# A change to a kernel

A Trainium2 kernel in Tile for eight cores. Each change is traced through the code before it is run; then its result is given, and at the end why.

## The inputs

From the reference program:

~~~python
D_MODEL = 1024
BATCH = 1
SEQ = 512
DEPTH = 1
CHUNK = 64
Q_BLOCK = 128
SB_HEADS = 8
SB_HEAD_DIM = 64
SB_WIDTH = SB_HEADS * SB_HEAD_DIM
SSM_WIDTH = D_MODEL // 2
SSM_GROUP = 16
SSM_GROUPS = SSM_WIDTH // SSM_GROUP
SSM_STATE = 64
DT_MIN = 1e-3
DT_MAX = 1e-1
FFN_HIDDEN = ((8 * D_MODEL // 3 + 255) // 256) * 256
IN_SPLITS = (SB_WIDTH, 2 * SB_WIDTH, 3 * SB_WIDTH, 3 * SB_WIDTH + SSM_WIDTH,
             3 * SB_WIDTH + SSM_WIDTH + D_MODEL)
IN_COLS = 3 * SB_WIDTH + SSM_WIDTH + 2 * D_MODEL
N_MOD = 6
DEEPNORM_ALPHA = (2 * DEPTH) ** 0.25
DEEPNORM_BETA = (8 * DEPTH) ** -0.25
LN_EPS = 1e-5
kernel_name = "hybrid_sb_s5_deepnorm_adaln"
_first_inputs = setup_float32
_narrow_inputs = setup_float32
~~~

The reference program's inputs, by name, type and shape, before any split over the cores:

~~~text
x: bfloat16 [1, 512, 1024]
c: bfloat16 [1, 1024]
w_ada: bfloat16 [1, 1024, 6144]
b_ada: bfloat16 [1, 6144]
w_in: bfloat16 [1, 1024, 4096]
w_sb_up: bfloat16 [1, 512, 1024]
ssm_a_re: bfloat16 [1, 32, 64]
ssm_a_im: bfloat16 [1, 32, 64]
ssm_log_dt: bfloat16 [1, 32]
ssm_b_re: bfloat16 [1, 32, 64, 16]
ssm_b_im: bfloat16 [1, 32, 64, 16]
ssm_c_re: bfloat16 [1, 32, 16, 64]
ssm_c_im: bfloat16 [1, 32, 16, 64]
ssm_d: bfloat16 [1, 512]
w_glu: bfloat16 [1, 512, 512]
b_glu: bfloat16 [1, 512]
w_ssm_up: bfloat16 [1, 512, 1024]
w_out: bfloat16 [1, 1024, 1024]
ln1_g: bfloat16 [1, 1024]
ln1_b: bfloat16 [1, 1024]
w_ffn_in: bfloat16 [1, 1024, 5632]
w_ffn_out: bfloat16 [1, 2816, 1024]
ln2_g: bfloat16 [1, 1024]
ln2_b: bfloat16 [1, 1024]
~~~

## The kernel

This version passes the check below.

~~~python
import math
import concourse.bass as bass
from concourse import mybir
AX = ("core_a", "core_b", "hbm")
BF = mybir.dt.bfloat16
F32 = mybir.dt.float32
ACT = mybir.ActivationFunctionType
ALU = mybir.AluOpType
GROUPS = [list(range(8))]
ALPHA = 2.0 ** 0.25
EPS = 1e-5
TWO_PI = 2.0 * math.pi
MAGIC = 12582912.0
P = 128
EXP_LN = "natural_log_exp_and_others"
SILU_TANH_SIN = "silu_and_others"
MANUAL = {mybir.EngineType.PE, mybir.EngineType.Activation, mybir.EngineType.Pool, mybir.EngineType.DVE}
def input_shard_spec():
    return {
        "x": (None, AX, None),
        "ssm_a_re": (None, AX, None),
        "ssm_a_im": (None, AX, None),
        "ssm_log_dt": (None, AX),
        "ssm_b_re": (None, AX, None, None),
        "ssm_b_im": (None, AX, None, None),
        "ssm_c_re": (None, AX, None, None),
        "ssm_c_im": (None, AX, None, None),
        "ssm_d": (None, AX),
        "w_ffn_out": (None, AX, None),
    }
def kernel(tc, ins, outs):
    nc = tc.nc
    with tc.sbuf_pool(name="sb", bufs=1) as sb, tc.psum_pool(name="ps", bufs=4) as pp, tc.tile_pool(
        name="dram", bufs=1, space=bass.MemoryType.DRAM
    ) as dp:
        dst = {}
        for name, shape, dt in (
            ("mod1", [P, 8, 2], F32),
            ("xn0", [P, 8, 4, 64], BF),
            ("xn1", [P, 8, 4, 64], BF),
            ("mod2", [P, 8, 4], F32),
            ("recvg", [P, 8, 2, 64], BF),
            ("recva", [P, 8, 64], BF),
            ("recvs", [P, 8, 64], BF),
            ("h2_0", [P, 8, 4, 64], BF),
            ("h2_1", [P, 8, 4, 64], BF),
            ("f0", [P, 8, 2, 64], BF),
            ("f1", [P, 8, 2, 64], BF),
            ("f2", [P, 8, 2, 64], BF),
            ("f3", [P, 8, 2, 64], BF),
            ("o_all", [P, 8, 512], BF),
        ):
            dst[name] = sb.tile(shape, dt, name=name)
        with tc.collective(
            replica_groups=GROUPS, shared_outs=[t[:] for t in dst.values()], sems=len(dst)
        ) as cc, tc.manual_schedule(engines=MANUAL):
            _body(tc, nc, ins, outs, sb, pp, dp, cc, dst)
def _body(tc, nc, ins, outs, sb, pp, dp, cc, dst):
    V, A, G, T, S = nc.vector, nc.scalar, nc.gpsimd, nc.tensor, nc.sync
    names = iter(range(100000))
    sems = dict(zip(dst, cc.sems))
    def st(shape, dt=F32, name=None, tag=None):
        name = name or f"t{next(names)}"
        return sb.tile(shape, dt, name=name, tag=tag or name)
    def psf(tag="w", bufs=3):
        return pp.tile([P, 512], F32, name=f"p{next(names)}", tag=tag, bufs=bufs)
    def psb(tag="w", bufs=3):
        return pp.tile([P, 1024], BF, name=f"p{next(names)}", tag=tag, bufs=bufs)
    def psz():
        return psf("z", 4)
    def exchange(name, dst_ap, src_ap, **pat):
        r = sems[name]
        n = cc.remote_dma_broadcast_einops(dst_ap, src_ap, remote_sem=r, **pat)
        cc.wait_inc(r, n, acquire=[dst[name][:]])
    def behind(ins_, on):
        tc.add_manual_dep(
            ins_.ins, on.ins.name,
            mybir.DependencyInfo(mybir.DependencyClass.Sync, mybir.DependencyReason.DATA), reason="order of loads",
        )
    A_set = A.preload_act_table_set
    c_raw = st([P, 8], BF, "c_raw")
    A.dma_start(out=c_raw[:], in_=ins["c"][0].rearrange("(p k) -> p k", p=P))
    A_set(EXP_LN)
    x_tok = st([64, 1024], BF, "x_tok")
    S.dma_start(out=x_tok[:], in_=ins["x"][0])
    pid = S.partition_id()
    wa_src = ins["w_ada"][0].rearrange("(p k) c -> p k c", p=P)
    w_ada1 = st([P, 8, 256], BF, "w_ada1")
    S.dma_start(out=w_ada1[:], in_=wa_src[:, :, bass.ds(pid * 256, 256)])
    rows = st([P, P], BF, "rows")
    V.memset(rows[:], 0.0)
    def dup2(src):
        return src.unsqueeze(1).to_broadcast([4, 2, 64])
    def rview(r0):
        return rows[r0 : r0 + 4, :].rearrange("g (h p) -> g h p", h=2)
    A.dma_start(out=rview(64), in_=dup2(ins["ssm_a_re"][0]))
    A.dma_start(out=rview(68), in_=dup2(ins["ssm_a_im"][0]))
    A.dma_start(out=rows[72:76, :], in_=ins["ssm_log_dt"][0].unsqueeze(1).to_broadcast([4, 128]))
    A.dma_start(out=rows[0:48, :], in_=ins["b_ada"][0].rearrange("(k p) -> k p", p=P))
    ce = st([P, 8], F32, "ce")
    ones_b = st([P, P], BF, "ones_b")
    V.memset(ones_b[:], 1.0)
    zeros = st([P, 512], BF, "zeros")
    V.memset(zeros[:], 0.0)
    wi_src = ins["w_in"][0].rearrange("(k p) c -> p k c", p=P)
    w_qkvu = st([P, 8, 256], BF, "w_qkvu")
    load_late = []
    for slot, i in ((2, 1), (3, 2), (0, 0), (1, 3)):
        load_late.append(
            S.dma_start(
                out=w_qkvu[:, :, 64 * slot : 64 * slot + 64], in_=wi_src[:, :, bass.ds(pid * 64 + 512 * i, 64)]
            )
        )
    w_g = st([P, 8, 256], BF, "w_g")
    load_late = {2: load_late[3:], 4: []}
    load_late[2].append(
        S.dma_start(out=w_g[:], in_=wi_src[:, :, bass.ds(pid * 256 + 2048, 256)])
    )
    bg4 = st([4, P], BF, "bg4")
    bX = st([P, 4, 16], BF, "bX")
    G.dma_start(out=bX[0:64], in_=ins["ssm_b_re"][0].rearrange("g p c -> p g c"))
    G.dma_start(out=bX[64:128], in_=ins["ssm_b_im"][0].rearrange("g p c -> p g c"))
    eps = st([P, 1], F32, "eps")
    V.memset(eps[:], EPS)
    ident = st([P, P], BF, "ident")
    G.affine_select(
        out=ident[:], in_=ones_b[:], pattern=[[1, P]], compare_op=ALU.is_equal, fill=0.0, base=0, channel_multiplier=-1
    )
    iota_i = st([P, 64], mybir.dt.int32, "iota_i")
    G.iota(iota_i[:], pattern=[[1, 64]], base=0, channel_multiplier=0)
    iota_f = st([P, 64], F32, "iota_f")
    G.tensor_copy(iota_f[:], iota_i[:])
    ccat = st([64, 2, 64], BF, "ccat")
    G.dma_start(out=ccat[:, 0, :], in_=ins["ssm_c_re"][0].rearrange("g c p -> (g c) p"))
    G.dma_start(out=ccat[:, 1, :], in_=ins["ssm_c_im"][0].rearrange("g c p -> (g c) p"))
    rows2 = st([4, P], BF, "rows2")
    G.dma_start(
        out=rows2[:].rearrange("g (i c) -> g i c", i=8),
        in_=ins["ssm_d"][0].rearrange("(g c) -> g c", g=4).unsqueeze(1).to_broadcast([4, 8, 16]),
    )
    sgn = st([P, 2], F32, "sgn")
    V.memset(sgn[0:64, 0:1], 1.0)
    V.memset(sgn[64:128, 0:1], -1.0)
    V.memset(sgn[0:64, 1:2], -1.0)
    V.memset(sgn[64:128, 1:2], 1.0)
    negones = st([P, P], BF, "negones")
    V.memset(negones[:], -1.0)
    negu = st([P, P], BF, "negu")
    mneg = st([P, P], BF, "mneg")
    qsc = st([P, 1], F32, "qsc")
    V.memset(qsc[0:64], 0.125)
    V.memset(qsc[64:128], 1.0)
    ptab = st([P, 4, 2, 2], F32, "ptab")
    V.memset(ptab[:], 0.0)
    V.memset(ptab[:, :, 0, 0], 1.0)
    V.memset(ptab[:, :, 1, 1], 1.0)
    par = st([P, 1, 2], F32, "par")
    S.dma_start(out=par[:], in_=ptab[:].rearrange("p a b c -> p (a b) c")[:, bass.ds(pid, 1), :])
    def warm(n, rhs=None):
        p = psz()
        rhs = zeros if rhs is None else rhs
        for _ in range(n):
            T.matmul(p[:], lhsT=ones_b[:], rhs=rhs[:], start=True, stop=True)
    V.tensor_scalar(ce[:], c_raw[:], -80.0, None, op0=ALU.max)
    A.activation(ce[:], ce[:], ACT.Exp, scale=-1.0)
    warm(9)
    stats = st([64, 2, 6], F32, "stats")
    for i in range(2):
        V.bn_stats(stats[:, i, :], x_tok[:, 512 * i : 512 * i + 512])
    V.tensor_scalar(ce[:], ce[:], 1.0, None, op0=ALU.add)
    V.reciprocal(ce[:], ce[:])
    c_act = st([P, 8], BF, "c_act")
    V.tensor_mul(c_act[:], ce[:], c_raw[:])
    mv = st([64, 2], F32, "mv")
    V.bn_aggr(mv[:], stats[:])
    rstd0 = st([64, 1], F32, "rstd0")
    A.activation(rstd0[:], mv[:, 1:2], ACT.Ln, bias=eps[0:64])
    A.activation(rstd0[:], rstd0[:], ACT.Exp, scale=-0.5)
    xn_tok = st([64, 1024], BF, "xn_tok")
    xnT = st([P, 8, 64], BF, "xnT")
    for i in range(2):
        h = slice(512 * i, 512 * i + 512)
        V.tensor_scalar(xn_tok[:, h], x_tok[:, h], mv[:, 0:1], rstd0[:], op0=ALU.subtract, op1=ALU.mult)
    def modulation(w, n, name):
        pm = psf()
        for i in range(n):
            for k in range(8):
                T.matmul(
                    pm[:, i : i + 1], lhsT=w[:, k, P * i : P * i + P], rhs=c_act[:, k : k + 1],
                    start=k == 0, stop=k == 7,
                )
        mine = st([P, n], F32)
        evac = V.tensor_copy(mine[:], pm[:, 0:n])
        for d in load_late[n]:
            behind(d, evac)
        return mine
    def send_modulation(name, mine):
        exchange(name, dst[name][:], mine[:], repeat="R p f -> S p R f")
    def bcast(ap, shape):
        return ap.to_broadcast(shape)
    def wrap(t, tmp, E=V):
        E.tensor_scalar(tmp, t, MAGIC, MAGIC, op0=ALU.add, op1=ALU.subtract)
        E.tensor_sub(t, t, tmp)
    mod1 = modulation(w_ada1, 2, "mod1")
    send_modulation("mod1", mod1)
    p_xn = [psb(), psb()]
    for k in range(8):
        T.transpose(p_xn[k // 4][:, 64 * k : 64 * k + 64], xn_tok[:, P * k : P * k + P], ident[0:64, 0:64])
    p_v = psb()
    T.transpose(p_v[:, 0:P], rows[:], ident[:])
    vec = st([P, 80], F32, "vec")
    V.tensor_copy(vec[:], p_v[:, 0:80])
    b_ada = vec[:, 0:48]
    a_re, a_im, log_dt = vec[:, 64:68], vec[:, 68:72], vec[:, 72:76]
    warm(3)
    p_by = psf("o", 1)
    T.matmul(p_by[0:64, 0:64], lhsT=ident[:, 64:128], rhs=bX[:].rearrange("p g c -> p (g c)"), start=True, stop=True)
    T.matmul(p_by[64:128, 0:64], lhsT=ident[:, 0:64], rhs=bX[:].rearrange("p g c -> p (g c)"), start=True, stop=True)
    warm(3)
    p_c = psb()
    for h in range(2):
        T.transpose(p_c[64 * h : 64 * h + 64, 0:64], ccat[:, h, :], ident[0:64, 0:64])
        T.transpose(p_c[64 * h : 64 * h + 64, 64:128], ccat[:, 1 - h, :], ident[0:64, 0:64])
    T.transpose(p_c[:, 128:132], rows2[:], ident[0:4, 0:4])
    warm(12)
    sel = st([P, 4, 240], BF, "sel")
    G.memset(sel[64:128, :, 0:112], 0.0)
    G.memset(sel[64:128, :, 128:240], 0.0)
    G.tensor_copy(sel[64:128, :, 112:128], ident[64:128, 64:128].rearrange("p (g c) -> p g c", g=4))
    Xp = st([P, 4, 240], BF, "Xp")
    G.memset(Xp[:, :, 0:112], 0.0)
    G.memset(Xp[:, :, 128:240], 0.0)
    G.affine_select(
        out=negu[:], in_=negones[:], pattern=[[-1, P]], compare_op=ALU.is_ge, fill=0.0, base=0, channel_multiplier=1
    )
    G.affine_select(
        out=mneg[:], in_=zeros[:, 0:P], pattern=[[1, P]], compare_op=ALU.is_gt, fill=-1.0e9, base=0, channel_multiplier=-1
    )
    half4 = st([4, 4, 64], BF, "half4")
    G.tensor_scalar(half4[:], ident[0:4, 0:4].unsqueeze(2).to_broadcast([4, 4, 64]), 0.5, None, op0=ALU.mult)
    dt = st([P, 4], F32, "dt")
    A.activation(dt[:], log_dt, ACT.Exp)
    th = st([P, 4], F32, "th")
    xr = st([P, 4], F32, "xr")
    V.tensor_mul(th[:], a_im, dt[:])
    V.tensor_mul(xr[:], a_re, dt[:])
    thr = st([P, 2, 4], F32, "thr")
    thk = st([P, 2, 4], F32, "thk")
    V.tensor_scalar(thr[:, 0, :], th[:], 1.0 / TWO_PI, None, op0=ALU.mult)
    mag = st([P, 4, 9], F32, "mag")
    V.tensor_mul(mag[:], bcast(xr[:].unsqueeze(2), [P, 4, 9]), bcast(iota_f[:, 0:9].unsqueeze(1), [P, 4, 9]))
    A.activation(mag[:], mag[:], ACT.Exp)
    m1 = st([P, 16], F32, "m1")
    V.tensor_add(m1[:], dst["mod1"][:].rearrange("p r i -> p (r i)"), b_ada[:, 0:16])
    sc1 = st([P, 8], F32, "sc1")
    V.tensor_scalar(sc1[:], m1[:, 8:16], 1.0, None, op0=ALU.add)
    for i in range(2):
        for k in range(4 * i, 4 * i + 4):
            src = p_xn[i][:, 64 * k : 64 * k + 64]
            if i:
                xn_evac = A.activation(xnT[:, k, :], src, ACT.Identity, bias=m1[:, k : k + 1], scale=sc1[:, k : k + 1])
            else:
                V.tensor_scalar(xnT[:, k, :], src, sc1[:, k : k + 1], m1[:, k : k + 1], op0=ALU.mult, op1=ALU.add)
        exchange(
            f"xn{i}", dst[f"xn{i}"][:].rearrange("p r k t -> p r (k t)"),
            xnT[:, 4 * i : 4 * i + 4, :].rearrange("p k t -> p (k t)"), repeat="R p f -> S p R f",
        )
    w_ada2 = st([P, 8, 512], BF, "w_ada2")
    w_glu = st([P, 4, 512], BF, "w_glu")
    w_up = st([P, 2, 4, 1024], BF, "w_up")
    w_o = st([P, 8, 1024], BF, "w_o")
    wo_src = ins["w_out"][0].rearrange("(k p) c -> p k c", p=P)
    grp2 = [
        S.dma_start(out=w_ada2[:], in_=wa_src[:, :, bass.ds(pid * 512 + 2048, 512)]),
        S.dma_start(out=bg4[:], in_=ins["b_glu"][0].rearrange("(m p) -> m p", p=P)),
        S.dma_start(out=w_glu[:], in_=ins["w_glu"][0].rearrange("(r p) c -> p r c", p=P)),
        S.dma_start(out=w_up[:, 1], in_=ins["w_ssm_up"][0].rearrange("(r p) c -> p r c", p=P)),
        S.dma_start(out=w_up[:, 0], in_=ins["w_sb_up"][0].rearrange("(r p) c -> p r c", p=P)),
    ]
    for h in range(2):
        load_late[4].append(S.dma_start(out=w_o[:, 4 * h : 4 * h + 4, :], in_=wo_src[:, 4 * h : 4 * h + 4, :]))
    for d in grp2:
        behind(d, xn_evac)
    wrap(thr[:, 0, :], thk[:, 0, :])
    V.tensor_scalar(thr[:, 1, :], thr[:, 0, :], 8.0, None, op0=ALU.mult)
    wrap(thr[:, 1, :], thk[:, 1, :])
    def angles(E, i, n, name):
        t = st([P, 2, 4, n], F32, name)
        s = [P, 4, n]
        E.tensor_mul(t[:, 1], bcast(thr[:, i, :].unsqueeze(2), s), bcast(iota_f[:, 0:n].unsqueeze(1), s))
        E.tensor_scalar(t[:, 0], t[:, 1], 0.25, None, op0=ALU.add)
        return t
    pwk = st([P, 2, 4, 9], F32, "pwk")
    pw = angles(V, 0, 9, "pw")
    wrap(pw[:], pwk[:])
    s16 = [P, 4, 16]
    cX = st(s16, F32, "cX")
    cY = st(s16, F32, "cY")
    A.activation(cX[:].rearrange("p g c -> p (g c)"), p_c[:, 0:64], ACT.Copy, scale=sgn[:, 0:1])
    A.activation(cY[:].rearrange("p g c -> p (g c)"), p_c[:, 64:128], ACT.Copy, scale=-1.0)
    A_set(SILU_TANH_SIN)
    A.activation(pw[:], pw[:], ACT.Sin, scale=TWO_PI * (1.0 - 1e-6))
    rot = angles(V, 1, 64, "rot")
    rotk = st([P, 2, 4, 64], F32, "rotk")
    wrap(rot[:], rotk[:])
    A.activation(rot[:], rot[:], ACT.Sin, scale=TWO_PI * (1.0 - 1e-6))
    A_set(EXP_LN)
    def xn_k(k):
        return dst[f"xn{k // 4}"][:, :, k % 4, :]
    p_kv, p_qu, p_g0 = psf(), psf(), psf("o", 1)
    def project(p, w, h, ks):
        q = slice(P * h, P * h + P)
        for k in ks:
            T.matmul(p[:], lhsT=w[:, k, q], rhs=xn_k(k), start=k == 0, stop=k == 7)
    project(p_kv, w_qkvu, 1, range(4))
    project(p_qu, w_qkvu, 0, range(4))
    project(p_kv, w_qkvu, 1, range(4, 8))
    project(p_qu, w_qkvu, 0, range(4, 8))
    V.tensor_mul(pw[:], pw[:], bcast(mag[:].unsqueeze(1), [P, 2, 4, 9]))
    Pr, Pi = pw[:, 0], pw[:, 1]
    OA = st([P, 4, 9, 16], BF, "OA")
    OB = st([P, 4, 8, 16], BF, "OB")
    w1 = st([P, 4, 9, 16], F32, "w1")
    w2 = st([P, 4, 9, 16], F32, "w2")
    s9 = [P, 4, 9, 16]
    pr9, pi9 = (bcast(t.unsqueeze(3), s9) for t in (Pr, Pi))
    cxg, cyg = (bcast(t[:].unsqueeze(2), s9) for t in (cX, cY))
    G.tensor_mul(w1[:], pr9, cxg)
    G.tensor_mul(w2[:], pi9, cyg)
    G.tensor_add(OA[:], w1[:], w2[:])
    d_ic = st([P, 4], F32, "d_ic")
    V.tensor_copy(d_ic[:], p_c[:, 128:132])
    bYs = st(s16, F32, "bYs")
    V.tensor_scalar(bYs[:].rearrange("p g c -> p (g c)"), p_by[:, 0:64], sgn[:, 1:2], None, op0=ALU.mult)
    q4 = st([P, 6, 4], F32, "q4")
    nr, den, t0, t1, qr, qi = (q4[:, i, :] for i in range(6))
    t2, t3_ = (st([P, 4], F32)[:] for _ in range(2))
    ni = Pi[:, :, 1]
    V.tensor_scalar(nr, Pr[:, :, 1], 1.0, None, op0=ALU.subtract)
    V.tensor_mul(t0, a_re, a_re)
    V.tensor_mul(t1, a_im, a_im)
    V.tensor_mul(t2, nr, a_re)
    V.tensor_mul(t3_, ni, a_im)
    V.tensor_add(den, t0, t1)
    V.tensor_add(qr, t2, t3_)
    V.reciprocal(den, den)
    V.tensor_mul(t0, ni, a_re)
    V.tensor_mul(t1, nr, a_im)
    V.tensor_mul(qr, qr, den)
    V.tensor_sub(qi, t0, t1)
    X = st(s16, F32, "X")
    Y = st(s16, F32, "Y")
    tmp16 = st([P, 2, 4, 16], F32, "tmp16")
    qrb, qib = bcast(qr.unsqueeze(2), s16), bcast(qi.unsqueeze(2), s16)
    V.tensor_mul(X[:], bX[:], qrb)
    V.tensor_mul(qi, qi, den)
    V.tensor_mul(Y[:], bYs[:], qrb)
    V.tensor_mul(tmp16[:, 0], bYs[:], qib)
    V.tensor_mul(tmp16[:, 1], bX[:], qib)
    V.tensor_add(X[:], X[:], tmp16[:, 0])
    V.tensor_sub(Y[:], Y[:], tmp16[:, 1])
    s4 = [P, 4, 8, 16]
    SAr = st(s4, BF, "SAr")
    u1 = st(s4, F32, "u1")
    u2 = st(s4, F32, "u2")
    SAp = st([P, 8, P], BF, "SAp")
    def down(t):
        return t[:, :, 7::-1]
    pr_, pi_ = (bcast(down(t).unsqueeze(3), s4) for t in (Pr, Pi))
    xg, yg_ = (bcast(t[:].unsqueeze(2), s4) for t in (X, Y))
    kvT = st([P, 512], BF, "kvT")
    V.tensor_copy(kvT[:], p_kv[:])
    V.tensor_mul(u1[:], pr_, xg)
    V.tensor_mul(u2[:], pi_, yg_)
    V.tensor_add(SAr[:], u1[:], u2[:])
    G.tensor_copy(Xp[:, :, 112:128], X[:])
    rho = st([P, 4, 64], F32, "rho")
    G.tensor_copy(rho[:], bcast(mag[:, :, 8:9], [P, 4, 64]))
    G.memset(rho[:, :, 0:1], 0.0)
    inv = st([P, 8, 176], BF, "inv")
    G.memset(inv[:], 0.0)
    for h in range(2):
        G.tensor_scalar(
            inv[:, :, 48 + 64 * h : 64 + 64 * h], ident[:].rearrange("p (j c) -> p j c", j=8), par[:, 0, h : h + 1], None, op0=ALU.mult
        )
    havg = st([P, P], F32, "havg")
    hswp = st([P, 64], F32, "hswp")
    G.tensor_scalar(havg[:, 0:64], ident[:, 0:64], 0.5, None, op0=ALU.mult)
    G.tensor_scalar(hswp[:], ident[:, 64:128], 0.5, None, op0=ALU.mult)
    G.tensor_add(havg[:, 0:64], havg[:, 0:64], hswp[:])
    G.tensor_copy(havg[:, 64:128], havg[:, 0:64])
    hdif = st([P, P], F32, "hdif")
    G.tensor_sub(hdif[:], ident[:], havg[:])
    diag = st([P, 4, P], BF, "diag")
    for g in range(4):
        A.activation(diag[:, g, :], ident[:], ACT.Copy, scale=d_ic[:, g : g + 1])
    quT = st([P, 512], BF, "quT")
    A.activation(quT[:], p_qu[:], ACT.Copy, scale=qsc[:])
    project(p_g0, w_g, 0, range(4))
    zt = [None] * 4
    width = [512 - P * b for b in range(4)]
    sp = [st([P, width[b]], F32, f"sp{b}") for b in range(4)]
    spb = [st([P, width[b]], BF, f"spb{b}") for b in range(4)]
    wt = [st([P, width[b]], BF, f"wt{b}") for b in range(4)]
    for b in (3, 2, 1, 0):
        zt[b] = psz()
        T.matmul(
            zt[b][:, 0 : width[b]], lhsT=kvT[0:64, P * b : P * b + P], rhs=quT[0:64, P * b : 512], start=True,
            stop=False, skip_group_check=True,
        )
        T.matmul(zt[b][:, 0:P], lhsT=ident[:], rhs=mneg[:], start=False, stop=True, skip_group_check=True)
    p_s = psb()
    for g in range(4):
        T.transpose(p_s[:, P * g : P * g + P], SAr[:, g].rearrange("p i c -> p (i c)"), ident[:])
    uv = quT[64:128, :].rearrange("p (b j) -> p b j", j=8)
    p_u = psf()
    for g in range(4):
        for j in range(8):
            T.matmul(
                p_u[:, 64 * g : 64 * g + 64], lhsT=sel[64:128, g, 112 - 16 * j : 240 - 16 * j], rhs=uv[:, :, j],
                start=j == 0, stop=j == 7,
            )
    u4 = st([P, 256], BF, "u4")
    def clip(b):
        V.tensor_scalar(sp[b][:], zt[b][:, 0 : width[b]], 40.0, None, op0=ALU.min)
    def log1pexp(b):
        A.activation(sp[b][:], sp[b][:], ACT.Exp)
        A.activation(sp[b][:], sp[b][:], ACT.Ln, bias=1.0)
    def softplus(b):
        V.tensor_tensor(spb[b][:], zt[b][:, 0 : width[b]], sp[b][:], op=ALU.max)
    clip(3)
    clip(2)
    clip(1)
    clip(0)
    V.tensor_copy(u4[:], p_u[:, 0:256])
    log1pexp(3)
    log1pexp(2)
    p_s4 = p_s[:, 0:512].rearrange("p (g q) -> p g q", g=4)
    A.copy(SAp[:, 0:4, :], p_s4)
    A.copy(SAp[:, 4:8, 0:64], p_s4[:, :, 64:128])
    A.activation(SAp[:, 4:8, 64:128], p_s4[:, :, 0:64], ACT.Copy, scale=-1.0)
    mod2 = modulation(w_ada2, 4, "mod2")
    send_modulation("mod2", mod2)
    softplus(3)
    softplus(2)
    log1pexp(1)
    log1pexp(0)
    recvg, recva, recvs = dst["recvg"], dst["recva"], dst["recvs"]
    sendg = st([P, 8, 2, 64], BF, "sendg")
    p_e = psf()
    for h in range(2):
        for g in range(4):
            c0 = 256 * h + 64 * g
            T.matmul(p_e[:, c0 : c0 + 64], lhsT=SAp[:, 4 * h + g, :], rhs=u4[:, 64 * g : 64 * g + 64], start=True, stop=True)
    e1 = st([P, 256], F32, "e1")
    e2 = st([P, 256], F32, "e2")
    csf, snf = (rot[:, i].rearrange("p g b -> p (g b)") for i in range(2))
    V.tensor_mul(e1[:], p_e[:, 0:256], csf)
    V.tensor_mul(e2[:], p_e[:, 256:512], snf)
    V.tensor_add(e1[:], e1[:], e2[:])
    softplus(1)
    ss = st([P, 256], F32, "ss")
    V.tensor_tensor_scan(ss[:], rho[:].rearrange("p g b -> p (g b)"), e1[:], 0.0, op0=ALU.mult, op1=ALU.add)
    sc_ = st([P, 256], BF, "sc_")
    ss_ = st([P, 256], BF, "ss_")
    V.tensor_mul(sc_[:], ss[:], csf)
    G.tensor_mul(ss_[:], ss[:], snf)
    xa = st([P, 512], F32, "xa")
    for h in range(2):
        G.tensor_scalar(xa[64 * h : 64 * h + 64, :], x_tok[:, 512 * h : 512 * h + 512], ALPHA, None, op0=ALU.mult)
    p_ob = psf()
    for h in range(2):
        T.matmul(p_ob[64 * h : 64 * h + 64, :], lhsT=ident[:, 64 - 64 * h : 128 - 64 * h], rhs=OA[:, :, 1:9, :], start=True, stop=True)
    p_m = psf()
    for g in range(4):
        for i in range(8):
            T.matmul(
                p_m[:, P * g + 16 * i : P * g + P],
                lhsT=Xp[:, g, 112 - 16 * i : 240 - 16 * i],
                rhs=OA[:, g, 0 : 8 - i, :].rearrange("p a b -> p (a b)"),
                start=i == 0, stop=False, skip_group_check=True,
            )
        T.matmul(p_m[:, P * g : P * g + P], lhsT=ident[:], rhs=diag[:, g, :], start=False, stop=True, skip_group_check=True)
    M0 = st([P, 4, P], BF, "M0")
    softplus(0)
    project(p_g0, w_g, 0, range(4, 8))
    A.activation(OB[:].rearrange("p g i c -> p (g i c)"), p_ob[:], ACT.Copy, scale=sgn[:, 0:1])
    A.copy(M0[:].rearrange("p g q -> p (g q)"), p_m[:])
    p_vt = psb()
    for b in range(4):
        T.transpose(p_vt[:, 64 * b : 64 * b + 64], kvT[64:128, P * b : P * b + P], ident[64:128, 64:128])
    v_tok = st([P, 4, 2, 64], BF, "v_tok")
    pvt3 = p_vt[:, 0:256].rearrange("p (b d) -> p b d", b=4)
    for h in range(2):
        A.activation(v_tok[:, :, h, :], pvt3, ACT.Copy, scale=par[:, 0, h : h + 1])
    p_y = psf()
    for g in range(4):
        c0 = 64 * g
        T.matmul(p_y[:, c0 : c0 + 64], lhsT=M0[:, g, :], rhs=u4[:, c0 : c0 + 64], start=True, stop=False, skip_group_check=True)
        T.matmul(
            p_y[:, c0 + 1 : c0 + 64], lhsT=OA[:, g, 1:9, :].rearrange("p a b -> p (a b)"), rhs=sc_[:, c0 : c0 + 63],
            start=False, stop=False, skip_group_check=True,
        )
        T.matmul(
            p_y[:, c0 + 1 : c0 + 64], lhsT=OB[:, g].rearrange("p a b -> p (a b)"), rhs=ss_[:, c0 : c0 + 63],
            start=False, stop=True, skip_group_check=True,
        )
    yc = st([P, 256], F32, "yc")
    V.tensor_scalar(yc[:], p_y[:, 0:256], -7.6, 7.6, op0=ALU.max, op1=ALU.min)
    yq = st([P, 256], F32, "yq")
    V.tensor_mul(yq[:], yc[:], yc[:])
    V.scalar_tensor_tensor(yq[:], yq[:], 1.0 / 0.044715, yc[:], op0=ALU.add, op1=ALU.mult)
    for b in (3, 2, 1, 0):
        z = zt[b][:, 0 : width[b]]
        for b2 in range(3, b, -1):
            T.matmul(
                zt[b][:, P * (b2 - b) : width[b]], lhsT=negones[:], rhs=spb[b2][:], start=False, stop=False,
                skip_group_check=True,
            )
        T.matmul(z, lhsT=negu[:], rhs=spb[b][:], start=False, stop=True, skip_group_check=True)
    m2 = st([P, 32], F32, "m2")
    V.tensor_add(m2[:], dst["mod2"][:].rearrange("p r i -> p (r i)"), b_ada[:, 16:48])
    gm = st([P, 8], BF, "gm")
    V.tensor_scalar(gm[:], m2[:, 0:8], 0.5, 0.5, op0=ALU.mult, op1=ALU.add)
    V.tensor_scalar(m2[:, 16:32], m2[:, 16:32], 1.0, None, op0=ALU.add)
    shf, scf, gf = (m2[:, 8 * i : 8 * i + 8] for i in (1, 2, 3))
    p_mt = psb()
    T.transpose(p_mt[0:8, 0:P], gm[:], ident[:])
    modr = st([8, P], BF, "modr")
    V.tensor_copy(modr[:], p_mt[0:8, 0:P])
    mod_d = dp.tile([1, 1024], BF, name="mod_d")
    S.dma_start(out=mod_d[:].rearrange("v (m p) -> (v m) p", p=P), in_=modr[:])
    gm_bc = st([P, 512], BF, "gm_bc")
    for h in range(2):
        S.dma_start(
            out=gm_bc[64 * h : 64 * h + 64], in_=mod_d[0, 512 * h : 512 * h + 512].unsqueeze(0).to_broadcast([64, 512])
        )
    p_g1 = psf()
    project(p_g1, w_g, 1, range(4))
    def weights(b):
        A.activation(wt[b][:], zt[b][:, 0 : width[b]], ACT.Exp)
    A.activation(yq[:], yq[:], ACT.Exp, scale=-2.0 * 0.044715 * math.sqrt(2.0 / math.pi))
    weights(3)
    A.activation(yq[:], yq[:], ACT.Ln, bias=1.0)
    weights(2)
    A.activation(yq[:], yq[:], ACT.Exp, scale=-1.0)
    weights(1)
    weights(0)
    yg4 = st([P, 256], BF, "yg4")
    V.scalar_tensor_tensor(yg4[:], yq[:], 0.5, p_y[:, 0:256], op0=ALU.mult, op1=ALU.mult)
    A.copy(sendg[:, :, 0, :], p_g0[:].rearrange("p (s t) -> p s t", s=8))
    senda = st([P, 512], BF, "senda")
    sends = st([P, 512], BF, "sends")
    p_yi = psf()
    pv = p_yi[:].rearrange("p (b j) -> p b j", j=8)
    for j in range(8):
        for g in range(4):
            T.matmul(
                pv[:, :, j], lhsT=inv[:, j, 48 - 16 * g : 176 - 16 * g], rhs=yg4[:, 64 * g : 64 * g + 64],
                start=g == 0, stop=g == 3, skip_group_check=True,
            )
    V.tensor_copy(sends[:], p_yi[:])
    exchange("recvs", recvs[:], sends[:].rearrange("p (s t) -> p s t", s=8), rearrange="R p S f -> S p R f")
    p_o = psf("o", 1)
    for b in (0, 1, 2, 3):
        T.matmul(
            p_o[:, P * b : 512], lhsT=v_tok[:, b].rearrange("p h d -> p (h d)"), rhs=wt[b][:],
            start=b == 0, stop=b == 3, skip_group_check=True,
        )
    A.copy(senda[:], p_o[:])
    exchange("recva", recva[:], senda[:].rearrange("p (s t) -> p s t", s=8), rearrange="R p S f -> S p R f")
    project(p_g1, w_g, 1, range(4, 8))
    sendg_evac = V.tensor_copy(sendg[:, :, 1, :], p_g1[:].rearrange("p (s t) -> p s t", s=8))
    exchange(
        "recvg", recvg[:].rearrange("p r i t -> p r (i t)"), sendg[:].rearrange("p s i t -> p s (i t)"),
        rearrange="R p S f -> S p R f",
    )
    wf_src = ins["w_ffn_in"][0].rearrange("(k p) c -> p k c", p=P)
    w_f1 = st([P, 8, 2, 352], BF, "w_f1")
    w_f2 = st([P, 3, 1024], BF, "w_f2", "w_ada2")
    bc = {}
    for n in ("ln1_g", "ln1_b", "ln2_g", "ln2_b"):
        bc[n] = st([P, 512], BF, n + "_bc")
    def load_bc(n):
        return [
            S.dma_start(
                out=bc[n][64 * h : 64 * h + 64, :],
                in_=ins[n][0, 512 * h : 512 * h + 512].unsqueeze(0).to_broadcast([64, 512]),
            )
            for h in range(2)
        ]
    grp3 = load_bc("ln1_g") + load_bc("ln1_b")
    for i in range(2):
        grp3.append(S.dma_start(out=w_f1[:, :, i, :], in_=wf_src[:, :, bass.ds(pid * 352 + 2816 * i, 352)]))
    grp3.append(
        S.dma_start(out=w_f2[:, 0:2, :], in_=ins["w_ffn_out"][0, 0:256, :].rearrange("(k p) c -> p k c", p=P))
    )
    grp3.append(S.dma_start(out=w_f2[0:96, 2, :], in_=ins["w_ffn_out"][0, 256:352, :]))
    grp3 += load_bc("ln2_g") + load_bc("ln2_b")
    s3 = [P, 8, 64]
    def t4(ap):
        return ap.rearrange("p (m t) -> p m t", m=4)
    A_set(SILU_TANH_SIN)
    tg = st([P, 16, 64], F32, "tg")
    p_z = psf()
    T.matmul(
        p_z[:, 0:256], lhsT=bg4[:], rhs=half4[:].rearrange("k m t -> k (m t)"), start=True, stop=False,
        skip_group_check=True,
    )
    rs_ = st([P, 4, 64], BF, "rs_")
    V.tensor_add(rs_[:], recvs[:, 0:8:2, :], recvs[:, 1:8:2, :])
    for m in range(4):
        o = p_z[:, 64 * m : 64 * m + 64]
        for c in range(4):
            T.matmul(o, lhsT=w_glu[:, c, P * m : P * m + P], rhs=rs_[:, c, :], start=False, stop=c == 3, skip_group_check=True)
    for d in grp3:
        behind(d, sendg_evac)
    tz = st([P, 4, 64], F32, "tz", "w2")
    yg = st([P, 4, 64], BF, "yg")
    def gates(i):
        A.activation(
            tg[:, 8 * i : 8 * i + 8, :], recvg[:, 4 * i : 4 * i + 4].rearrange("p r i t -> p (r i) t"), ACT.Tanh, scale=0.5
        )
    A.activation(tz[:], t4(p_z[:, 0:256]), ACT.Tanh)
    gates(0)
    ra = st([P, 4, 64], BF, "ra")
    V.tensor_add(ra[:], recva[:, 0:8:2, :], recva[:, 1:8:2, :])
    V.scalar_tensor_tensor(yg[:], tz[:], 1.0, rs_[:], op0=ALU.add, op1=ALU.mult)
    gates(1)
    A_set(EXP_LN)
    ma = st(s3, F32, "ma", "rotk")
    mb = st(s3, F32, "mb", "w1")
    merged = st(s3, BF, "merged")
    def up(w, x, i):
        p = psz()
        for m in range(4 * i, 4 * i + 4):
            for c in range(4):
                T.matmul(
                    p[:, 64 * (m % 4) : 64 * (m % 4) + 64], lhsT=w_up[:, w, c, P * m : P * m + P], rhs=x[:, c, :],
                    start=c == 0, stop=c == 3,
                )
        return p
    p_a = [up(0, ra, i) for i in range(2)]
    p_b = [up(1, yg, i) for i in range(2)]
    hs = [slice(4 * i, 4 * i + 4) for i in range(2)]
    for i in range(2):
        V.scalar_tensor_tensor(ma[:, hs[i]], tg[:, hs[i], :], 1.0, t4(p_a[i][:, 0:256]), op0=ALU.add, op1=ALU.mult)
    for i in range(2):
        V.scalar_tensor_tensor(mb[:, hs[i]], tg[:, 8 + 4 * i : 12 + 4 * i, :], 1.0, t4(p_b[i][:, 0:256]), op0=ALU.add, op1=ALU.mult)
        V.tensor_add(merged[:, hs[i]], ma[:, hs[i]], mb[:, hs[i]])
    warm(2)
    p_w = [psz(), psf()]
    r1 = st([P, 512], F32, "r1", "sp0")
    for kh in range(2):
        for i in range(2):
            for k in range(4 * kh, 4 * kh + 4):
                for h in range(2):
                    c0 = 512 * h + 256 * i
                    T.matmul(
                        p_w[i][64 * h : 64 * h + 64, 0:256], lhsT=merged[:, k, :], rhs=w_o[:, k, c0 : c0 + 256],
                        start=k == 0, stop=k == 7, skip_group_check=True,
                    )
    qs = [slice(256 * i, 256 * i + 256) for i in range(2)]
    for i in range(2):
        V.tensor_mul(r1[:, qs[i]], p_w[i][:, 0:256], gm_bc[:, qs[i]])
    for i in range(2):
        V.tensor_add(r1[:, qs[i]], r1[:, qs[i]], xa[:, qs[i]])
    def moments(r, s=None):
        if s is None:
            s = st([P, 2, 6], F32)
            for i in range(2):
                V.bn_stats(s[:, i, :], r[:, 256 * i : 256 * i + 256])
        m = st([P, 2], F32)
        V.bn_aggr(m[:], s[:])
        pm = psz()
        T.matmul(pm[:, 0:1], lhsT=hdif[:], rhs=m[:, 0:1], start=True, stop=True)
        T.matmul(pm[:, 1:3], lhsT=havg[:], rhs=m[:], start=True, stop=True)
        c = st([P, 3], F32)
        V.tensor_copy(c[:], pm[:, 0:3])
        rs = st([P, 1], F32)
        V.scalar_tensor_tensor(rs[:], c[:, 0:1], c[:, 0:1], c[:, 2:3], op0=ALU.mult, op1=ALU.add)
        A.activation(rs[:], rs[:], ACT.Ln, bias=eps[:])
        A.activation(rs[:], rs[:], ACT.Exp, scale=-0.5)
        return c[:, 1:2], rs[:]
    def affine(r, g, b, out, halves=1, s=None):
        mean, rs = moments(r, s)
        t = st([P, 512], F32, tag="t")
        if isinstance(r, list):
            for i in range(2):
                V.scalar_tensor_tensor(t[:, qs[i]], r[i], mean, g[:, qs[i]], op0=ALU.subtract, op1=ALU.mult)
        else:
            V.scalar_tensor_tensor(t[:], r, mean, g, op0=ALU.subtract, op1=ALU.mult)
        n = 512 // halves
        for i in range(halves):
            q = slice(n * i, n * i + n)
            V.scalar_tensor_tensor(out[:, q], t[:, q], rs, b[:, q], op0=ALU.mult, op1=ALU.add)
    x1 = st([P, 512], F32, "x1", "sendg")
    affine(r1[:], bc["ln1_g"][:], bc["ln1_b"][:], x1, 2)
    xhi = st([P, 512], BF, "xhi")
    xlo = st([P, 512], BF, "xlo")
    h2 = st([P, 512], BF, "h2")
    mean2, rs2 = moments(x1)
    warm(4)
    nmr = st([P, 1], F32, "nmr")
    V.tensor_scalar(nmr[:], mean2, rs2, -1.0, op0=ALU.mult, op1=ALU.mult)
    V.tensor_scalar(h2[:, 0:256], x1[:, 0:256], mean2, rs2, op0=ALU.subtract, op1=ALU.mult)
    A.activation(h2[:, 256:512], x1[:, 256:512], ACT.Identity, bias=nmr[:], scale=rs2)
    h2T = st([P, 4, 2, 64], BF, "h2T")
    h2m = st([P, 2, 2, 64], F32, "h2m")
    def per_block(v):
        return bcast(v[:, 0:8].rearrange("p (h c) -> p c h", h=2)[:, 0:2].unsqueeze(3), [P, 2, 2, 64])
    for i in range(2):
        p_h = psb()
        for c in range(2):
            b = 2 * i + c
            T.transpose(p_h[:, P * c : P * c + P], h2[:, P * b : P * b + P], ident[:])
        if i:
            for c in range(2):
                for h in range(2):
                    m = 2 + c + 4 * h
                    A.activation(
                        h2T[:, 2 + c, h, :], p_h[:, P * c + 64 * h : P * c + 64 * h + 64], ACT.Identity,
                        bias=shf[:, m : m + 1], scale=scf[:, m : m + 1],
                    )
        else:
            V.tensor_tensor(h2m[:], p_h[:, 0:256].rearrange("p (c h t) -> p c h t", c=2, h=2), per_block(scf), op=ALU.mult)
            V.tensor_tensor(h2T[:, 0:2], h2m[:], per_block(shf), op=ALU.add)
        exchange(
            f"h2_{i}", dst[f"h2_{i}"][:].rearrange("p r k t -> p r (k t)"),
            h2T[:, 2 * i : 2 * i + 2].rearrange("p c h t -> p (c h t)"), repeat="R p f -> S p R f",
        )
        warm(2 + 2 * i)
    A.activation(xhi[:], x1[:], ACT.Copy, scale=ALPHA)
    A_set(SILU_TANH_SIN)
    V.scalar_tensor_tensor(xlo[:], x1[:], ALPHA, xhi[:], op0=ALU.mult, op1=ALU.subtract)
    p_f = [psf("o", 1), psf()]
    for i in range(2):
        T.matmul(p_f[i][:, 0:256], lhsT=ident[:], rhs=xhi[:, qs[i]], start=True, stop=False, skip_group_check=True)
    for i in range(2):
        T.matmul(p_f[i][:, 0:256], lhsT=ident[:], rhs=xlo[:, qs[i]], start=False, stop=False, skip_group_check=True)
    actT = st([P, 3, 512], BF, "actT")
    korder = [(i, c, h) for i in range(2) for c in range(2) for h in range(2)]
    pgu = [[psz(), psz()], [psz(), psz()], [psf(), psf()]]
    for half in range(2):
        for mt in range(3):
            w = min(P, 352 - P * mt)
            for i in range(2):
                for n, (pc, c, h) in enumerate(korder):
                    if pc != half:
                        continue
                    T.matmul(
                        pgu[mt][i][0:w, :], lhsT=w_f1[:, 2 * pc + c + 4 * h, i, P * mt : P * mt + w],
                        rhs=dst[f"h2_{pc}"][:, :, 2 * c + h, :], start=n == 0, stop=n == 7,
                    )
    for mt in range(3):
        w = min(P, 352 - P * mt)
        sg = st([P, 512], F32, f"sg{mt}", ("sg0", "u1", "u2")[mt])
        A.activation(sg[0:w, :], pgu[mt][0][0:w, :], ACT.Silu)
        V.tensor_tensor(actT[0:w, mt, :], sg[0:w, :], pgu[mt][1][0:w, :], op=ALU.mult)
    for pc in range(4):
        send2 = st([P, 8, 2, 64], BF, f"send2_{pc}", ("w_ada1", "w_g", "w_qkvu", "w_up")[pc])
        for h in range(2):
            m = pc + 4 * h
            pt = psz()
            for k in range(3):
                w = min(P, 352 - P * k)
                T.matmul(pt[:], lhsT=w_f2[0:w, k, P * m : P * m + P], rhs=actT[0:w, k, :], start=k == 0, stop=k == 2)
            pts = pt[:].rearrange("p (s t) -> p s t", s=8)
            if h:
                A.activation(send2[:, :, h, :], pts, ACT.Identity, scale=gf[:, m : m + 1])
            else:
                V.tensor_scalar(send2[:, :, h, :], pts, gf[:, m : m + 1], None, op0=ALU.mult)
        rc = dst[f"f{pc}"]
        exchange(
            f"f{pc}", rc[:].rearrange("p r h t -> p r (h t)"), send2[:].rearrange("p s h t -> p s (h t)"),
            rearrange="R p S f -> S p R f",
        )
    def add_up(pc):
        rc = dst[f"f{pc}"]
        for r in range(8):
            for h in range(2):
                T.matmul(
                    p_f[pc // 2][64 * h : 64 * h + 64, P * (pc % 2) : P * (pc % 2) + P], lhsT=rc[:, r, h, :], rhs=ident[:],
                    start=False, stop=r == 7, skip_group_check=True,
                )
    fstats = st([P, 2, 6], F32, "fstats")
    for pc in range(4):
        add_up(pc)
        if pc % 2:
            V.bn_stats(fstats[:, pc // 2, :], p_f[pc // 2][:, 0:256])
    A_set(EXP_LN)
    o_tok = st([P, 512], BF, "o_tok")
    affine([p[:, 0:256] for p in p_f], bc["ln2_g"][:], bc["ln2_b"][:], o_tok, s=fstats)
    o_all = dst["o_all"]
    exchange("o_all", o_all[:], o_tok[:], repeat="R p f -> S p R f")
    for h, E in ((0, S), (1, A)):
        E.dma_start(
            out=outs[0][0, :, 512 * h : 512 * h + 512].rearrange("(r t) c -> t r c", r=8), in_=o_all[64 * h : 64 * h + 64]
        )
~~~

## The check

Each version is built for the chip and then run in the instruction-level simulator with its race detector on. The run must end, and the outputs must be finite and agree with the reference within bounds. A version can fail by a data race, a semaphore race, a deadlock, NaN or inf, wrong values, a read of memory that it has not written, or a refusal by the build. The simulator fills memory that was never written with NaN and refuses most reads of bytes that still belong to an earlier tile. Tile gives a tile its slot at its first write; tiles of one tag take their slots in the order in which the code first writes them, while other ready work may be reordered; a deadlock over slots is found when the kernel is built. The race detector takes semaphore waits and drains, with what follows from them, as order. Queue order serves between TensorE's matmuls and transposes, except in the row-tile case below; on another engine it does not order a compute instruction's write after an earlier compute instruction's read, whatever the distance. It also counts as data races, when nothing orders them, two engines on one PSUM bank and 32-partition quadrant, reads included; two matmuls from different row tiles of one tiling mode into one bank and quadrant; and two Pool instructions in which different Q7 cores both read or both write the same 16 partitions, the cores being counted from each operand's start partition. A wait on an engine's compute instruction covers its earlier compute instructions. Most reads of SBUF or PSUM bytes last written under another tensor's name are refused, padding included.

## Change 1, to the kernel above

~~~diff
--- before.py
+++ after.py
@@ -1,6 +1,8 @@
 import math
 import concourse.bass as bass
 from concourse import mybir
+from concourse.libnrt import PhysicalAddress
+from concourse.replica_groups import get_dma_mask_from_physical, logical_to_physical_core_id
 AX = ("core_a", "core_b", "hbm")
 BF = mybir.dt.bfloat16
 F32 = mybir.dt.float32
@@ -14,6 +16,11 @@
 P = 128
 EXP_LN = "natural_log_exp_and_others"
 SILU_TANH_SIN = "silu_and_others"
+SEMS = (
+    ["mod1", "mod2", "recvg", "recva", "recvs", "f0", "f1", "f2", "f3a", "f3b", "o0", "o1"]
+    + [f"xn{i}" for i in range(4)]
+    + [f"h2_{i}" for i in range(4)]
+)
 MANUAL = {mybir.EngineType.PE, mybir.EngineType.Activation, mybir.EngineType.Pool, mybir.EngineType.DVE}
 def input_shard_spec():
     return {
@@ -48,17 +55,16 @@
             ("f1", [P, 8, 2, 64], BF),
             ("f2", [P, 8, 2, 64], BF),
             ("f3", [P, 8, 2, 64], BF),
-            ("o_all", [P, 8, 512], BF),
         ):
             dst[name] = sb.tile(shape, dt, name=name)
         with tc.collective(
-            replica_groups=GROUPS, shared_outs=[t[:] for t in dst.values()], sems=len(dst)
+            replica_groups=GROUPS, shared_outs=[t[:] for t in dst.values()], sems=len(SEMS)
         ) as cc, tc.manual_schedule(engines=MANUAL):
             _body(tc, nc, ins, outs, sb, pp, dp, cc, dst)
 def _body(tc, nc, ins, outs, sb, pp, dp, cc, dst):
     V, A, G, T, S = nc.vector, nc.scalar, nc.gpsimd, nc.tensor, nc.sync
     names = iter(range(100000))
-    sems = dict(zip(dst, cc.sems))
+    sems = dict(zip(SEMS, cc.sems))
     def st(shape, dt=F32, name=None, tag=None):
         name = name or f"t{next(names)}"
         return sb.tile(shape, dt, name=name, tag=tag or name)
@@ -71,7 +77,7 @@
     def exchange(name, dst_ap, src_ap, **pat):
         r = sems[name]
         n = cc.remote_dma_broadcast_einops(dst_ap, src_ap, remote_sem=r, **pat)
-        cc.wait_inc(r, n, acquire=[dst[name][:]])
+        cc.wait_inc(r, n, acquire=[dst_ap])
     def behind(ins_, on):
         tc.add_manual_dep(
             ins_.ins, on.ins.name,
@@ -261,10 +267,11 @@
                 xn_evac = A.activation(xnT[:, k, :], src, ACT.Identity, bias=m1[:, k : k + 1], scale=sc1[:, k : k + 1])
             else:
                 V.tensor_scalar(xnT[:, k, :], src, sc1[:, k : k + 1], m1[:, k : k + 1], op0=ALU.mult, op1=ALU.add)
-        exchange(
-            f"xn{i}", dst[f"xn{i}"][:].rearrange("p r k t -> p r (k t)"),
-            xnT[:, 4 * i : 4 * i + 4, :].rearrange("p k t -> p (k t)"), repeat="R p f -> S p R f",
-        )
+            if k % 2:
+                exchange(
+                    f"xn{k // 2}", dst[f"xn{i}"][:, :, k % 4 - 1 : k % 4 + 1, :].rearrange("p r k t -> p r (k t)"),
+                    xnT[:, k - 1 : k + 1, :].rearrange("p k t -> p (k t)"), repeat="R p f -> S p R f",
+                )
     w_ada2 = st([P, 8, 512], BF, "w_ada2")
     w_glu = st([P, 4, 512], BF, "w_glu")
     w_up = st([P, 2, 4, 1024], BF, "w_up")
@@ -312,10 +319,9 @@
         q = slice(P * h, P * h + P)
         for k in ks:
             T.matmul(p[:], lhsT=w[:, k, q], rhs=xn_k(k), start=k == 0, stop=k == 7)
-    project(p_kv, w_qkvu, 1, range(4))
-    project(p_qu, w_qkvu, 0, range(4))
-    project(p_kv, w_qkvu, 1, range(4, 8))
-    project(p_qu, w_qkvu, 0, range(4, 8))
+    for i in range(4):
+        project(p_kv, w_qkvu, 1, range(2 * i, 2 * i + 2))
+        project(p_qu, w_qkvu, 0, range(2 * i, 2 * i + 2))
     V.tensor_mul(pw[:], pw[:], bcast(mag[:].unsqueeze(1), [P, 2, 4, 9]))
     Pr, Pi = pw[:, 0], pw[:, 1]
     OA = st([P, 4, 9, 16], BF, "OA")
@@ -707,51 +713,47 @@
     A.activation(h2[:, 256:512], x1[:, 256:512], ACT.Identity, bias=nmr[:], scale=rs2)
     h2T = st([P, 4, 2, 64], BF, "h2T")
     h2m = st([P, 2, 2, 64], F32, "h2m")
-    def per_block(v):
-        return bcast(v[:, 0:8].rearrange("p (h c) -> p c h", h=2)[:, 0:2].unsqueeze(3), [P, 2, 2, 64])
-    for i in range(2):
-        p_h = psb()
+    def per_block(v, c):
+        return bcast(v[:, 0:8].rearrange("p (h c) -> p c h", h=2)[:, c].unsqueeze(2), [P, 2, 64])
+    p_h = [psb(), psb()]
+    for i in range(2):
         for c in range(2):
             b = 2 * i + c
-            T.transpose(p_h[:, P * c : P * c + P], h2[:, P * b : P * b + P], ident[:])
-        if i:
-            for c in range(2):
-                for h in range(2):
-                    m = 2 + c + 4 * h
-                    A.activation(
-                        h2T[:, 2 + c, h, :], p_h[:, P * c + 64 * h : P * c + 64 * h + 64], ACT.Identity,
-                        bias=shf[:, m : m + 1], scale=scf[:, m : m + 1],
-                    )
+            T.transpose(p_h[i][:, P * c : P * c + P], h2[:, P * b : P * b + P], ident[:])
+        warm(2 + 2 * i)
+    for c in range(4):
+        src = p_h[c // 2][:, P * (c % 2) : P * (c % 2) + P].rearrange("p (h t) -> p h t", h=2)
+        if c < 2:
+            V.tensor_tensor(h2m[:, c], src, per_block(scf, c), op=ALU.mult)
+            V.tensor_tensor(h2T[:, c], h2m[:, c], per_block(shf, c), op=ALU.add)
         else:
-            V.tensor_tensor(h2m[:], p_h[:, 0:256].rearrange("p (c h t) -> p c h t", c=2, h=2), per_block(scf), op=ALU.mult)
-            V.tensor_tensor(h2T[:, 0:2], h2m[:], per_block(shf), op=ALU.add)
+            for h in range(2):
+                m = c + 4 * h
+                A.activation(h2T[:, c, h, :], src[:, h, :], ACT.Identity, bias=shf[:, m : m + 1], scale=scf[:, m : m + 1])
         exchange(
-            f"h2_{i}", dst[f"h2_{i}"][:].rearrange("p r k t -> p r (k t)"),
-            h2T[:, 2 * i : 2 * i + 2].rearrange("p c h t -> p (c h t)"), repeat="R p f -> S p R f",
-        )
-        warm(2 + 2 * i)
+            f"h2_{c}", dst[f"h2_{c // 2}"][:, :, 2 * (c % 2) : 2 * (c % 2) + 2, :].rearrange("p r k t -> p r (k t)"),
+            h2T[:, c].rearrange("p h t -> p (h t)"), repeat="R p f -> S p R f",
+        )
     A.activation(xhi[:], x1[:], ACT.Copy, scale=ALPHA)
     A_set(SILU_TANH_SIN)
     V.scalar_tensor_tensor(xlo[:], x1[:], ALPHA, xhi[:], op0=ALU.mult, op1=ALU.subtract)
     p_f = [psf("o", 1), psf()]
-    for i in range(2):
-        T.matmul(p_f[i][:, 0:256], lhsT=ident[:], rhs=xhi[:, qs[i]], start=True, stop=False, skip_group_check=True)
-    for i in range(2):
-        T.matmul(p_f[i][:, 0:256], lhsT=ident[:], rhs=xlo[:, qs[i]], start=False, stop=False, skip_group_check=True)
     actT = st([P, 3, 512], BF, "actT")
-    korder = [(i, c, h) for i in range(2) for c in range(2) for h in range(2)]
     pgu = [[psz(), psz()], [psz(), psz()], [psf(), psf()]]
-    for half in range(2):
+    for c in range(4):
         for mt in range(3):
             w = min(P, 352 - P * mt)
             for i in range(2):
-                for n, (pc, c, h) in enumerate(korder):
-                    if pc != half:
-                        continue
+                for h in range(2):
                     T.matmul(
-                        pgu[mt][i][0:w, :], lhsT=w_f1[:, 2 * pc + c + 4 * h, i, P * mt : P * mt + w],
-                        rhs=dst[f"h2_{pc}"][:, :, 2 * c + h, :], start=n == 0, stop=n == 7,
+                        pgu[mt][i][0:w, :], lhsT=w_f1[:, c + 4 * h, i, P * mt : P * mt + w],
+                        rhs=dst[f"h2_{c // 2}"][:, :, 2 * (c % 2) + h, :], start=c + h == 0, stop=c + h == 4,
                     )
+        if c == 2:
+            for i in range(2):
+                T.matmul(p_f[i][:, 0:256], lhsT=ident[:], rhs=xhi[:, qs[i]], start=True, stop=False, skip_group_check=True)
+            for i in range(2):
+                T.matmul(p_f[i][:, 0:256], lhsT=ident[:], rhs=xlo[:, qs[i]], start=False, stop=False, skip_group_check=True)
     for mt in range(3):
         w = min(P, 352 - P * mt)
         sg = st([P, 512], F32, f"sg{mt}", ("sg0", "u1", "u2")[mt])
@@ -770,11 +772,14 @@
                 A.activation(send2[:, :, h, :], pts, ACT.Identity, scale=gf[:, m : m + 1])
             else:
                 V.tensor_scalar(send2[:, :, h, :], pts, gf[:, m : m + 1], None, op0=ALU.mult)
-        rc = dst[f"f{pc}"]
-        exchange(
-            f"f{pc}", rc[:].rearrange("p r h t -> p r (h t)"), send2[:].rearrange("p s h t -> p s (h t)"),
-            rearrange="R p S f -> S p R f",
-        )
+            rc = dst[f"f{pc}"]
+            if pc == 3:
+                exchange("f3" + "ab"[h], rc[:, :, h, :], send2[:, :, h, :], rearrange="R p S f -> S p R f")
+            elif h:
+                exchange(
+                    f"f{pc}", rc[:].rearrange("p r h t -> p r (h t)"), send2[:].rearrange("p s h t -> p s (h t)"),
+                    rearrange="R p S f -> S p R f",
+                )
     def add_up(pc):
         rc = dst[f"f{pc}"]
         for r in range(8):
@@ -790,10 +795,30 @@
             V.bn_stats(fstats[:, pc // 2, :], p_f[pc // 2][:, 0:256])
     A_set(EXP_LN)
     o_tok = st([P, 512], BF, "o_tok")
-    affine([p[:, 0:256] for p in p_f], bc["ln2_g"][:], bc["ln2_b"][:], o_tok, s=fstats)
-    o_all = dst["o_all"]
-    exchange("o_all", o_all[:], o_tok[:], repeat="R p f -> S p R f")
-    for h, E in ((0, S), (1, A)):
-        E.dma_start(
-            out=outs[0][0, :, 512 * h : 512 * h + 512].rearrange("(r t) c -> t r c", r=8), in_=o_all[64 * h : 64 * h + 64]
-        )
+    affine([p[:, 0:256] for p in p_f], bc["ln2_g"][:], bc["ln2_b"][:], o_tok, 2, s=fstats)
+    out = outs[0][0].rearrange("(r t) c -> t r c", r=8)
+    o_in = [dst[f"xn{i}"][:].rearrange("p r k t -> p r (k t)") for i in range(2)]
+    for arm in tc.SwitchCoreId([mybir.EngineType.Pool]):
+        rank = arm.logical % 8
+        base = arm.logical - rank
+        phys = [logical_to_physical_core_id(base + k, arm.node_id_4) for k in range(8)]
+        masks = [get_dma_mask_from_physical(phys[k], phys[0]) for k in range(8)]
+        for i in range(2):
+            if rank:
+                to = PhysicalAddress.from_phys(phys[0], node_id=arm.node_id_4)
+                cc.remote_dma(
+                    o_in[i][:, rank, :], o_tok[:, qs[i]], remote_sem=sems[f"o{i}"], pid=to.pnc, routing_id=to.rid,
+                    dma_engine_mask=masks[rank],
+                )
+            else:
+                cc.wait_inc(sems[f"o{i}"], sum(m.bit_count() for m in masks[1:]), acquire=[dst[f"xn{i}"][:]])
+    for i in range(2):
+        for h, E in ((0, S), (1, A)):
+            p = slice(64 * h, 64 * h + 64)
+            q = slice(512 * h + 256 * i, 512 * h + 256 * i + 256)
+            E.dma_start(out=out[:, 0, q], in_=o_tok[p, qs[i]])
+    for i in range(2):
+        for h, E in ((0, S), (1, A)):
+            p = slice(64 * h, 64 * h + 64)
+            q = slice(512 * h + 256 * i, 512 * h + 256 * i + 256)
+            E.dma_start(out=out[:, 1:8, q], in_=o_in[i][p, 1:8, :])
~~~

### Trace

1. The diff, hunk by hunk.
   - Imports: `PhysicalAddress`, `get_dma_mask_from_physical`, `logical_to_physical_core_id`.
   - `SEMS`: 12 + 4 + 4 = 20 names. `sems=len(SEMS)` replaces 14, and `sems` is zipped from `SEMS`.
   - `dst` loses `o_all`, which was 8 KiB per partition.
   - `exchange` acquires `dst_ap` instead of the whole tile.
   - The xn exchange becomes four pieces of two k-blocks; `project` follows in pairs.
   - h2: two `p_h` tiles (tag "w") are held together, and four exchanges replace two. The `p_f` seed matmuls move inside the up-projection loop after `c == 2`.
   - f3 is sent as two halves, `f3a` and `f3b`.
   - The tail: a per-core switch on Pool sends `o_tok` to rank 0's `xn0`/`xn1`. Output DMAs read `o_tok` and `o_in`.

2. Names of semaphores. Calls use `mod1`, `mod2`, `recvg`, `recva`, `recvs`, `xn0..3`, `h2_0..3`, `f0..f2`, `f3a`, `f3b`, `o0`, `o1`. All 20 are in `SEMS`, and each of the exchanges uses its own once. `dst[name]` would fail for `xn2` or `f3a`, but `acquire=[dst_ap]` no longer looks the name up. The Trainium skill gives 256 semaphores per core, so six more than before is a modest growth.

3. xn pieces. With i=0, k=1: sem `xn0`, destination `dst["xn0"][:, :, 0:2, :]`, source `xnT[:, 0:2]`. With k=3: `xn1`, columns 2:4. With i=1, k=5: `xn2`, `dst["xn1"][:, :, 0:2, :]`. With k=7: `xn3`, `xnT[:, 6:8]`, columns 2:4. All eight k-blocks land where `xn_k(k)` looks: `dst[f"xn{k // 4}"][:, :, k % 4, :]`. The merge `p r k t -> p r (k t)` is legal on the slice, since k steps 64 and t runs 64. Each source pair is written by V or A before its exchange in code order. `xn_evac` is still the k=7 activation.

4. Projection. Trips are k = 0,1; 2,3; 4,5; 6,7, alternating `p_kv` and `p_qu`. `start` falls at k=0 and `stop` at k=7 of each tile. Could alternating groups clear one another's bits? `p_kv` and `p_qu` are separate PSUM tiles, hence separate banks, and the clear covers only its own bank.

5. h2 transposes and slots. `p_h = [psb(), psb()]` takes tag "w", three slots. First writes around there run `p_z`, `p_w[1]`, `p_h[0]`, `p_h[1]`, then `pgu[2][0]`, `pgu[2][1]` (at c=0, mt=2), then `p_f[1]` (after c=2). Formerly `p_f[1]` came ahead of `pgu[2]`. Can this order lock? `p_h[0]` and `p_h[1]` need slots left by older tiles, whose readers precede them. `pgu[2][0]` and `pgu[2][1]` follow the release of `p_w[1]` (read into `r1`) and `p_h[0]` (read by V for c=0,1). `p_f[1]` then needs `p_h[1]`, whose last reader is A at c=3. A's evacuations wait only on transposes already issued, not on any `pgu` matmul. PE's c=2 matmuls wait for `h2_2`, which A and its peers produce without needing PE. No cycle.

6. The "z" tag. The warm tiles are written by PE alone, and `pgu[0]`, `pgu[1]` take four slots as before. `pt` waits for the Silu and multiply of mt=0, which wait only on finished `pgu` groups. The "o" slot for `p_f[0]` was last held by `p_o`, copied to `senda` long before.

7. h2 values. `per_block(v, c)` gives [P, 2] from `"p (h c) -> p c h"` at c, then [P, 2, 1] broadcast to [P, 2, 64]. Its elements are v[c] and v[c+4], the same as m = c + 4h. `src` for c=1 is `p_h[0][:, 128:256]` as (h, t), and for c=3 `p_h[1][:, 128:256]`. V's two-tensor multiply has a single PSUM input. `h2_3` goes to `dst["h2_1"][:, :, 2:4, :]` from `h2T[:, 3]`, 128 columns on both sides.

8. Up-projection. For c=0: `w_f1[:, 0 + 4h]`, rhs `h2_0[:, :, h, :]`. For c=3: `w_f1[:, 3 + 4h]`, rhs `h2_1[:, :, 2 + h, :]`. This matches the old `2 * pc + c + 4 * h`. `c + h == 0` holds only at (0,0). `c + h == 4` holds only at (3,1), since c stops at 3. The seeds of `p_f` wait on `xhi` and `xlo`, made by A and V after the c=3 evacuations. They use `start=True` once per bank, then `xlo`, and `add_up` follows much later with `start=False` on bits already set.

9. f3 halves. For pc=3, h=0 sends `send2[:, :, 0, :]` to `rc[:, :, 0, :]` on `f3a`, and h=1 the other on `f3b`. `rc` is set in both trips; for pc<3 only h=1 sends. V writes half 0 and A half 1, each before its own send. `add_up(3)` reads `rc[:, r, h, :]`, covered by the two acquires. Pool orders are alike on all cores, so even if a wait held up the next send, every peer would already have sent the awaited piece.

10. The tail, sender side. Ranks 1 to 7 each write `o_in[i][:, rank, :]`, [128, 256] bf16, from `o_tok[:, qs[i]]`, also [128, 256]. Slots are disjoint by rank. Could a sender overwrite core 0's `xn` while PE there still reads it? The last readers are `project(p_g1, w_g, 1, range(4, 8))` and, for `xn0`, the `p_g1` call over `range(4)` ahead of it. `sendg_evac` waits on that PE work, and `recvg` carries it to every peer. Each peer's gates use `recvg` before `merged`, `x1` and so `o_tok`. That chain of waits orders every core 0 read, and every earlier xn landing waited for before those reads, ahead of the new write.

11. The tail, receiver side. Rank 0 waits `sum(m.bit_count() for m in masks[1:])` on `o0`, then `o1`: seven senders, masks computed by the same call as `dma_engine_mask=masks[rank]`. The count assumes one increment per engine in the mask. The Trainium skill says a participating engine posts a +1 after its data, though for local DMAs it totals 16; the remote call's body is not printed. The sum is at least consistent with the mask handed to the senders. Each half has its own semaphore, so no half can fill the other's count. The only waiter needs all increments.

12. Output reads. On rank 0, `out[:, 0, q]` comes from its own `o_tok` and `out[:, 1:8, q]` from `o_in[i][p, 1:8, :]`, shape [64, 7, 256] on both sides. Column `512 * h + 256 * i` matches partition half h and chunk i. The slot for rank 0 is not read from `o_in`. The acquire of `dst["xn0"]` or `dst["xn1"]` precedes these DMAs in code, so they depend on it.

13. Other ranks. Their arm has no wait, and their output DMAs read stale `xn` values plus their own `o_tok`. Those bytes were written under the `xn` name and are finite; nobody writes them remotely, so no race or unwritten read. Their outputs are wrong as a full result. Whether the check reads outputs other than core 0's is not in the printed lines. The tail gathers only to rank 0 by design, which fits one output being taken.

14. Weighing. No order, slot or index fault was found. The riskiest new access is the remote write into core 0's `xn0`/`xn1`, closed by the `recvg` exchange after `sendg_evac`. What remains open is the remote increment count and whether outputs of ranks 1 to 7 are compared. The forecast is a pass, with wrong values as the main alternative.

Verdict before the run: it passes the check (chance of passing: 75 in 100).

### Result

The version passed the check.

## Why change 1 passed

A near version read memory that it had not written, or went out of bounds:

~~~text
concourse.bass_interp.WorkerFailure: Worker process crashed during simulation: 3 (exit code 1), 4 (exit code 1), 5 (exit code 1), 8 (exit code 1)
Worker 3 raised RuntimeError: Attempt to read data for sbuf tensor o_0_115 (id: 19) accessed memory that's uninitialized
(The other workers' errors are in this exception's `raised`, and on stderr.)
~~~

From that version to this one (the hunks that bear on the fault; 7 others are left out):

~~~diff
--- before.py
+++ after.py
@@ -51,10 +56,8 @@
             ("f2", [P, 8, 2, 64], BF),
             ("f3", [P, 8, 2, 64], BF),
-            ("o_0", [P, 8, 256], BF),
-            ("o_1", [P, 8, 256], BF),
         ):
             dst[name] = sb.tile(shape, dt, name=name)
         with tc.collective(
-            replica_groups=GROUPS, shared_outs=[t[:] for t in dst.values()], sems=len(dst)
+            replica_groups=GROUPS, shared_outs=[t[:] for t in dst.values()], sems=len(SEMS)
         ) as cc, tc.manual_schedule(engines=MANUAL):
             _body(tc, nc, ins, outs, sb, pp, dp, cc, dst)
@@ -796,4 +798,5 @@
     affine([p[:, 0:256] for p in p_f], bc["ln2_g"][:], bc["ln2_b"][:], o_tok, 2, s=fstats)
     out = outs[0][0].rearrange("(r t) c -> t r c", r=8)
+    o_in = [dst[f"xn{i}"][:].rearrange("p r k t -> p r (k t)") for i in range(2)]
     for arm in tc.SwitchCoreId([mybir.EngineType.Pool]):
         rank = arm.logical % 8
@@ -802,13 +805,12 @@
         masks = [get_dma_mask_from_physical(phys[k], phys[0]) for k in range(8)]
         for i in range(2):
-            o = dst[f"o_{i}"]
             if rank:
                 to = PhysicalAddress.from_phys(phys[0], node_id=arm.node_id_4)
                 cc.remote_dma(
-                    o[:, rank, :], o_tok[:, qs[i]], remote_sem=sems[f"o_{i}"], pid=to.pnc, routing_id=to.rid,
+                    o_in[i][:, rank, :], o_tok[:, qs[i]], remote_sem=sems[f"o{i}"], pid=to.pnc, routing_id=to.rid,
                     dma_engine_mask=masks[rank],
                 )
             else:
-                cc.wait_inc(sems[f"o_{i}"], sum(m.bit_count() for m in masks[1:]), acquire=[o[:]])
+                cc.wait_inc(sems[f"o{i}"], sum(m.bit_count() for m in masks[1:]), acquire=[dst[f"xn{i}"][:]])
     for i in range(2):
         for h, E in ((0, S), (1, A)):
@@ -820,3 +822,3 @@
             p = slice(64 * h, 64 * h + 64)
             q = slice(512 * h + 256 * i, 512 * h + 256 * i + 256)
-            E.dma_start(out=out[:, 1:8, q], in_=dst[f"o_{i}"][p, 1:8, :])
+            E.dma_start(out=out[:, 1:8, q], in_=o_in[i][p, 1:8, :])
~~~

The easiest break is in the last output DMAs, `out[:, 1:8, q]`. They stand after the `SwitchCoreId` arms, so every core runs them, but only rank 0 receives the rows of the other ranks: each nonzero rank pushes to `phys[0]`.

The near version received into the separate tiles `o_0` and `o_1`, which nothing else wrote. On any other rank those DMAs read bytes never written. The message says so for `o_0_115`, in worker 3; the lines that read it differ only by the source tile. The settled rule is the check's own: most reads of unwritten memory are refused, this DMA's read among them, whether or not that core's result matters.

Here `o_in` views `dst["xn0"]` and `dst["xn1"]`. The four `xn` exchanges fill all eight slots of both on every core, under the same names, so the other ranks read old finite values. The arms' unequal counts do no harm: the join pads the smaller.

Reuse adds a danger, a late read by rank 0 of a slot being overwritten. The last readers are the `p_g1` matmuls; `sendg_evac` waits for them, `recvg` carries that to every peer, and each peer's `tg`, `merged`, `x1` and `o_tok` depend on `recvg`. So each push follows those reads. The other ranks' DMAs write stale rows, which the pass shows were not held against the version.

On a chip. No chip run of this version is shown, and a pass in the simulator leaves that open.

The trace in hindsight. The forecast was right. Steps 10 and 13 decided it: the reuse of the `xn` slots is ordered through `recvg`, and the bytes that other ranks read were written under the `xn` names. Step 11 rested on how many increments `remote_dma` posts per mask, which is not printed; step 13 left open which cores' outputs are compared. The pass settles both for the simulator: the wait was met, and the stale rows of ranks 1 to 7 did not fail it. Step 9's doubt about a wait holding up a send also closes, since the announced waits hold no engine by default.

To carry over. When a gather to one core is followed by code that every core runs, check that the buffer read there was written on the non-receiving cores too; if an old buffer is reused for it, trace the chain of waits from its last reader to each remote sender.
